# A change to a kernel

A Trainium2 kernel in raw Bass. Each change is traced through the code before it is run; then its result is given, and at the end why.

## The inputs

From the reference program:

~~~python
D_MODEL = 1024
BATCH = 1
SEQ = 256
DEPTH = 2
DEC_BATCH = 8
DEC_SEQ = 16
PAST_LEN = 256
CHUNK = 64
N_HEADS = 16
HEAD_DIM = D_MODEL // N_HEADS
D_FF = 2816
CONV_K = 31
N_A = DEPTH // 2
N_B = DEPTH - N_A
N_SUB = 3
ALPHA = float((2 * DEPTH) ** 0.25)
BETA = float((8 * DEPTH) ** -0.25)
Q_BLOCK = 128
LN_EPS = 1e-5
kernel_name = 'yoco_conformer_fox_stream_step'
_drawn_inputs = setup_inputs
def setup_inputs(seed: int = 0) -> dict:
    key = jax.random.key(seed)
    ks = jax.random.split(key, 40)
    n = lambda i, shape, s: jax.random.normal(ks[i], shape, jnp.float32) * s
    D = D_MODEL
    return {
        'x_prompt': n(0, (BATCH, SEQ, D), 1.0),
        'x_sample': n(1, (DEC_BATCH, DEC_SEQ, D), 1.0),
        'cache_conv': n(2, (N_A, DEC_BATCH, CONV_K - 1, D), 0.5),
        'cache_k': n(3, (DEC_BATCH, PAST_LEN, N_HEADS, HEAD_DIM), 1.0),
        'cache_v': n(4, (DEC_BATCH, PAST_LEN, N_HEADS, HEAD_DIM), BETA),
        'cache_logf': jax.nn.log_sigmoid(3.0 + n(5, (DEC_BATCH, PAST_LEN, N_HEADS), 1.0)),
        'c_prompt': n(6, (BATCH, D), 1.0),
        'c_sample': n(7, (DEC_BATCH, D), 1.0),
        'w_ada': n(8, (DEPTH, D, N_SUB * 3 * D), 0.1 * D ** -0.5),
        'b_ada': n(9, (DEPTH, N_SUB * 3 * D), 0.01),
        'ln_g': 1.0 + n(10, (DEPTH, N_SUB, D), 0.01),
        'ln_b': n(11, (DEPTH, N_SUB, D), 0.01),
        'ffn_w_gate': n(12, (DEPTH, 2, D, D_FF), D ** -0.5),
        'ffn_w_up': n(13, (DEPTH, 2, D, D_FF), D ** -0.5),
        'ffn_w_down': n(14, (DEPTH, 2, D_FF, D), BETA * D_FF ** -0.5),
        'pw1_w': n(15, (N_A, D, 2 * D), D ** -0.5),
        'pw1_b': n(16, (N_A, 2 * D), 0.01),
        'dw_w': n(17, (N_A, CONV_K, D), CONV_K ** -0.5),
        'dw_b': n(18, (N_A, D), 0.01),
        'conv_ln_g': 1.0 + n(19, (N_A, D), 0.01),
        'conv_ln_b': n(20, (N_A, D), 0.01),
        'pw2_w': n(21, (N_A, D, D), BETA * D ** -0.5),
        'pw2_b': n(22, (N_A, D), 0.01),
        'w_ada_kv': n(23, (D, 2 * D), 0.1 * D ** -0.5),
        'b_ada_kv': n(24, (2 * D,), 0.01),
        'w_k': n(25, (D, D), D ** -0.5),
        'w_v': n(26, (D, D), BETA * D ** -0.5),
        'w_f': n(27, (D, N_HEADS), D ** -0.5),
        'b_f': jnp.linspace(1.0, 6.0, N_HEADS, dtype=jnp.float32) + n(28, (N_HEADS,), 0.01),
        'w_q': n(29, (N_B, D, D), D ** -0.5),
        'w_o': n(30, (N_B, D, D), BETA * D ** -0.5),
    }
def setup_inputs(seed=0):
    import zlib
    import numpy as np
    out = dict(_drawn_inputs(seed))
    spreads = {}
    factors = {'cache_logf': 8.0,
     'b_ada': 3.721,
     'pw1_b': 5.351,
     'dw_b': 8.0,
     'conv_ln_g': 8.0,
     'conv_ln_b': 8.0,
     'pw2_b': 7.823,
     'b_ada_kv': 3.964}
    for name, (base, spread) in spreads.items():
        noise = np.random.default_rng([zlib.crc32(name.encode()), seed]).standard_normal(out[name].shape)
        drawn = base * np.exp(spread * noise) if base else spread * noise
        out[name] = __import__('jax').numpy.asarray(drawn.astype(out[name].dtype))
    for name, factor in factors.items():
        out[name] = (out[name] * factor).astype(out[name].dtype)
    return out
~~~

## The kernel

This version passes the check below. Parts that the changes do not touch are left out, as marked.

~~~python
from contextlib import ExitStack
import numpy as np
import concourse.bass as bass
from concourse import mybir
F32 = mybir.dt.float32
F32R = mybir.dt.float32r
ALU = mybir.AluOpType
ACT = mybir.ActivationFunctionType
AX = mybir.AxisListType
P = 128
D = 1024
KT = D // P
SEQ = 256
DB, DS = 8, 16
T = SEQ + DB * DS
FF = 2816
FT = FF // P
PAST = 256
# ... lines 19 to 25 stand in the diff
UR = UROW - 2
NG = 1 + DB
ALPHA = float(4 ** 0.25)
EPS = 1e-5
UNIT = 1024
RING = 4
NB32 = T // 32
DOWN_K = ((0, 8), (8, 7), (15, 7))
def down_parts(dd):
    return DOWN_K if dd == 0 else DOWN_K[::-1]
FFN_UNITS = 2 * FT + 3 * KT
NK = PAST + DS
NEG = -1e30
U_FFN0 = 0
U_PW1 = U_FFN0 + FFN_UNITS
U_PW2 = U_PW1 + 2 * KT
U_FFN1 = U_PW2 + KT
U_K = U_FFN1 + FFN_UNITS
U_V = U_K + KT
U_FFN2 = U_V + KT
# ... lines 46 to 65 left out
_par("dw_b", KT)
_par("dw_rest", REST * KT)
# ... lines 68 to 74 left out
NCUM, NCS = DB * NK + SEQ, DB * NK
# ... lines 76 to 97 left out
def build_program(nc, W, ADA0, ADA, par_d, con_d, x_d, c_d, conv_d, cw_d, kt_d, v_d, lf_d, wf_d,
                  y_o, kT_o, v_o, lf_o, conv_o, nc_d):
    with ExitStack() as ctx:
        place = [(nc.sbuf_base + 31) // 32 * 32]
        def at(name, shape, offset, dt=F32):
            return nc.alloc_sbuf_tensor_at(name, shape, dt, offset=offset)
        def sb(name, shape, dt=F32):
            n = int(np.prod(shape[1:])) * 4
            o = place[0]
            place[0] += (n + 31) // 32 * 32
            return at(name, shape, o, dt)
        def sem(name):
            return ctx.enter_context(nc.semaphore(name))
        xa = sb("xa", [P, KT, T])
        z = sb("z", [P, KT, T])
        hH = sb("hH", [P, KT, T], F32R)
        hL = sb("hL", [P, KT, T], F32R)
        raw = sb("raw", [P, RING, UNIT])
        wH = sb("wH", [P, RING, UNIT], F32R)
        wL = sb("wL", [P, RING, UNIT], F32R)
        araw = sb("araw", [P, 2, 2, 512])
        hid = place[0]
        hidH = sb("hidH", [P, FT, T], F32R)
        hidL = sb("hidL", [P, FT, T], F32R)
        BLK = KT * T * 4
        land = at("land", [P, FIRST_CHUNKS, 2, 4, 256], hid)
        h32 = at("h32", [P, KT, T], hid + 3 * BLK)
        uF = at("uF", [P, KT, UW], hid)
        taps4 = at("taps4", [P, 2, QUADS + 1, P], hid + 4 * KT * UW)
        o4 = hid + 4 * KT * UW + 8 * (QUADS + 1) * P
        conv_in = at("conv_in", [P, KT, DB, HIST], o4)
        u4 = at("u4", [P, 3, 4, UW], o4)
        u4_tail = at("u4_tail", [P, 2, UW], o4 + 48 * UW)
        conv_st = at("conv_st", [P, KT - 1, HIST * NG], o4)
        assert o4 + 4 * KT * DB * HIST <= hid + 3 * BLK and o4 + 4 * (KT - 1) * HIST * NG <= hid + 3 * BLK
        assert o4 + 56 * UW <= hid + 2 * FT * T * 4
        kvH = at("kvH", [P, KT, T], hid, F32R)
        kvL = at("kvL", [P, KT, T], hid + BLK, F32R)
        kv32 = at("kv32", [P, KT, T], hid + 2 * BLK)
        kF = at("kF", [P, KT, T], hid + 3 * BLK)
        vS = at("vS", [P, 3, D], hid + 4 * BLK)
        hH_off = hH.manual_sbuf_range[0]
        lfA = at("lfA", [H, NCUM], hH_off)
        lfS = lfA[:, 0:DB * NK].rearrange("h (b n) -> h b n", b=DB)
        lfP = lfA[:, DB * NK:NCUM]
        hL_off = hL.manual_sbuf_range[0]
        piece_at = {"raw": araw, "H": at("gapH", [P, 3, 2, 512], hH_off), "L": at("gapL", [P, 3, 2, 512], hL_off),
                    "Z": at("gapZ", [P, 2, 2, 512], z.manual_sbuf_range[0] + 4096),
                    "D": at("gapD", [P, 6, 2, 512], hid), "E": at("gapE", [P, 4, 2, 512], hid + 4 * BLK)}
        lf_l = at("lf_l", [H, T], hL_off)
        lf_m = at("lf_m", [H, T], hL_off + 4 * T)
        lf_e = at("lf_e", [H, T], hL_off + 8 * T)
        lf_g = at("lf_g", [H, T], hL_off + 12 * T)
        lf_n = at("lf_n", [H, T], hL_off + 16 * T)
        q32 = at("q32", [P, KT, T], hid)
        KA = at("KA", [P, KT, SEQ], hid + 12288)
        VA = at("VA", [P, 2, D], hid + 20480)
        qP = at("qP", [P, 2, 2, SEQ], hid + 28672)
        Kn = at("Kn", [P, KT, DB * DS], araw.manual_sbuf_range[0])
        KTb = at("KTb", [P, 2, KT, PAST], hid + 32768)
        Vb = at("Vb", [P, 2, 2, D], hid + 49152)
# ... lines 159 to 166 left out
        qbd = sb("qbd", [P, 2, KT, 2 * DS])
        u4_own = sb("u4_own", [P, UW])
        u4_low = at("u4_low", [P, UW], craw.manual_sbuf_range[0])
        assert craw.manual_sbuf_range[0] + 4 * UW <= u4_own.manual_sbuf_range[0]
# ... lines 171 to 180 left out
        epS = sb("epS", [P, 2, DB * DS])
        zs = sb("zs", [P, T])
        rstd = sb("rstd", [P, T])
        mS = sb("mS", [P, T])
        vC = sb("vC", [P, 3, NB32])
        cS = sb("cS", [P, T])
# ... lines 187 to 197 left out
        ncX, ncXL = at("ncX", [P, NCX], sqs.manual_sbuf_range[0]), at("ncXL", [P, NCX], rstd.manual_sbuf_range[0])
        ncXH = at("ncXH", [P, NCX], mS.manual_sbuf_range[0], F32R)
# ... lines 200 to 202 left out
        tapsT = at("tapsT", [P, QUADS, P], tmp.manual_sbuf_range[0])
        sg_off = sg.manual_sbuf_range[0]
        conv_end = at("conv_end", [P, HIST * NG], sg_off)
        prS = [at("prS0", [P, NK], sg_off), at("prS1", [P, 512], sg_off + 4 * NK), at("prS2", [P, NK], hid + 65536),
# ... lines 207 to 209 left out
        gap_c = [at(f"gapC{i}", [P, 2, 512], offset) for i, offset in enumerate(
            (tmp.manual_sbuf_range[0], hid + 4 * KT * UW, o4 + 32 * UW, o4 + 32 * UW + 4096))]
        assert tmp.manual_sbuf_range[0] + 4096 <= zs.manual_sbuf_range[0]
        z0R = at("z0R", [P, T], cS.manual_sbuf_range[0], F32R)
        wfR = at("wfR", [P, KT, 3, H], hid + 65536, F32R)
# ... lines 215 to 217 left out
        bank = [ctx.enter_context(nc.psum_tensor(f"bank{i}", [P, 512], F32)) for i in range(8)]
        MEAN, VAR, ADB = bank[6], bank[4], bank[7]
        def pcol(name, c=0, n=1):
            a = PAR[name][0]
            return par[:, bass.ds(a + c, n)]
        par_in, wf_in, con_in, c_in, convc_in, lf_in, conv_out = (sem(n) for n in (
            "par_in", "wf_in", "con_in", "c_in", "convc_in", "lf_in", "conv_out"))
        x_in = [sem(f"x_in{i}") for i in range(4)]
        quarter_in = [sem(f"quarter_in{i}") for i in range(4)]
        land_in = [sem(f"land_in{i}") for i in range(FIRST_CHUNKS)]
        w_in = [sem(f"w_in{i}") for i in range(RING)]
        w_hi = sem("w_hi")
        w_lo = sem("w_lo")
        w_used = sem("w_used")
        piece_in = {p: sem(f"{p}_in") for p in ("raw0", "raw1", "Z0", "Z1", *GAP_B, *GAP_C, *GAP_E, *GAP_F, "H0", "H1", "D0", "D1")}
        a0_mm, a0_tv, a0_mod = (sem(n) for n in ("a0_mm", "a0_tv", "a0_mod"))
        a_mm, a_tv, a_mod = (sem(n) for n in ("a_mm", "a_tv", "a_mod"))
        cact_ok, scaled_par, zeroed = sem("cact_ok"), sem("scaled_par"), sem("zeroed")
        z_ready = sem("z_ready")
        c_mm, cs_done, xc_done, xcp_done, y0_done, z0_round = (sem(n) for n in (
            "c_mm", "cs_done", "xc_done", "xcp_done", "y0_done", "z0_round"))
        sq_done, sqs_done, ys_done, mean_ok, var_ok = (sem(n) for n in (
            "sq_done", "sqs_done", "ys_done", "mean_ok", "var_ok"))
        ms_done, sd_done = sem("ms_done"), sem("sd_done")
        vr_done, zc_done, zn_done = (sem(n) for n in ("vr_done", "zc_done", "zn_done"))
        mt_done, moments_done, root_done = (sem(n) for n in ("mt_done", "moments_done", "root_done"))
        ab0_done, ab_done, hp_done, hs1_done, hs_done, hh_done, hl_done, xa_done = (sem(n) for n in (
            "ab0_done", "ab_done", "hp_done", "hs1_done", "hs_done", "hh_done", "hl_done", "xa_done"))
        sm_done = sem("sm_done")
        gm_done = sem("gm_done")
        ep1_done = sem("ep1_done")
        sg_done, prod, hidh, hidl = (sem(n) for n in ("sg_done", "prod", "hidh", "hidl"))
# ... lines 250 to 256 stand in the diff
        kv_out, nc_out, fin_out = sem("kv_out"), sem("nc_out"), sem("fin_out")
        nc_parts, conr_done, ncp_in, ncs_in, ncr_done, ncx_in, ncx_out = (sem(n) for n in (
            "nc_parts", "conr_done", "ncp_in", "ncs_in", "ncr_done", "ncx_in", "ncx_out"))
        q_done, qp_done, qbd_done, nc_zero = (sem(n) for n in ("q_done", "qp_done", "qbd_done", "nc_zero"))
        ka_in, va_in, kn_in = sem("ka_in"), sem("va_in"), sem("kn_in")
        sk_in, sv_in = ([sem(f"{n}{i}") for i in range(2)] for n in ("sk_in", "sv_in"))
        turn_mm, turned = sem("turn_mm"), sem("turned")
        s_mm, nm_done, p_done, ri_done, pn_done, t_mm, pt_done, pv_mm, pv_free = (sem(n) for n in (
            "s_mm", "nm_done", "p_done", "ri_done", "pn_done", "t_mm", "pt_done", "pv_mm", "pv_free"))
        y_done = sem("y_done")
        TAP_PLACE = ((0, 0), (1, 0), (0, 1), (1, 1), (0, 2), (2, 0), (0, 3), (1, 2))
        GATE_VEC = [V_L0 + 2, V_L0 + 5, V_L0 + 8, V_L1 + 2, V_L1 + 5, V_L1 + 8]
        MODS = [(-1, 0, V_L0, False), (0, 1, V_L0 + 3, False), (2, 2, V_L0 + 6, False),
                (3, 3, V_KV, True), (3, 3, V_L1, False), (4, 4, V_L1 + 3, False), (5, 5, V_L1 + 6, False)]
        LAST_MEANS, LAST_BANKS = 3, (0, 1, 2, 3, 7)
        VECTOR_STREAMS = 1
        FIRST_STREAMS = {0: 1, 2: 2, 3: 3, 4: 5, 5: 6}
        M_S0, M_S1, M_PW2, M_S2, M_KV, M_S3, M_S4, M_O, M_S5 = range(9)
        FFN_M = [M_S0, M_S2, M_S3, M_S5]
# ... lines 276 to 284 left out
        B_CONV, B_CONV_GAP, B_PW2_GAP, B_O_GAP = 9, (10, 11, 12), (13, 14, 15), (34, 35)
        def streams(ap):
            return ap.rearrange("p k (b t) -> p k b t", b=DB)
# ... lines 288 to 291 left out
        def window(ap, q):
            return (ap[:, q:q + SEQ],
                    ap[:, HIST + SEQ:UROW].rearrange("p (b t) -> p b t", b=DB)[:, :, q:q + DS])
        def sums_before(n):
            return sum(SUMMED[:n]) - 3 * n
        def tiles_before(n):
            return sums_before(n) + sum(m in ROUNDED for m in range(n))
        def over_tokens(ap, k):
            return ap.unsqueeze(3).to_broadcast([P, k, DB, DS])
        def piece_tile(place):
            if place in GAP_C:
                return gap_c[int(place[-1])][:]
            return piece_at[place[:-1]][:, int(place[-1])]
        def eaten(q):
            return 2 + q + 1
        def last_in(places, s):
            return eaten(max(4 * b + kq for b in s for kq in range(4) if PLACES[b][kq][0] in places))
        def shifted_tile(d, g):
            if d % 4 < 3:
                return u4[:, d % 4, g]
            return (u4_own[:], u4_tail[:, 0], u4_tail[:, 1], u4_low[:])[g]
        def shifted_rows(queue, d, t):
# ... lines 314 to 319 stand in the diff
        def load_taps(queue, d):
            queue.dma_start(tap_tile(d), cw_d[d].rearrange("p (q c) -> p q c", q=QUADS))\
                .then_inc(taps_in[TAP_PLACE[d][0]], 16)
        block = ctx.enter_context(nc.Block())
        @block.sync
        def _(sp):
            def w_unit(n, slot, wait=True):
                if wait:
                    sp.wait_ge(w_lo, n - (RING - 1))
                sp.dma_start(raw[:, slot, :], W[n]).then_inc(w_in[slot], 16)
            def w_units(n, count, wait=True):
                for j in range(count):
                    w_unit(n + j, j % RING, wait)
            def piece(s, kq):
                place, before = PLACES[s][kq], PIECE_USES[4 * s + kq][1]
                if before is not None and place in LOOP4:
                    sp.wait_ge(a_mm, eaten(before))
                sp.dma_start(piece_tile(place), ADA[4 * s + kq]).then_inc(piece_in[place], 16)
            def loop_piece(s, kq):
                sp.wait_ge(a_mm, 4 * s + kq - 1)
                sp.dma_start(piece_tile(LOOP4[kq]), ADA[4 * s + kq]).then_inc(piece_in[LOOP4[kq]], 16)
            def ffn(fi):
# ... lines 342 to 356 left out
                if n_up:
                    w_units(u + 2 * RING, RING)
                    for kq in range(4):
                        w_unit(u + 3 * RING + kq, kq)
                        if kq == 2:
                            mi, e = Z_FREE[fi]
                            sp.wait_ge(hp_done, KT * mi + KT)
                            sp.wait_ge(xa_done, KT * e + KT)
# ... lines 365 to 418 left out
            def conv_tile(d):
                sp.wait_ge(u_done, 2 + d + 1)
                if d > 3:
                    sp.wait_ge(cv_mm, d - 3)
                for t in range(2):
                    shifted_rows(sp, d, t)
                if 2 < d < KT - 1:
                    sp.wait_ge(cv_mm, d - 2)
# ... lines 427 to 430 left out
            piece(B_CONV, 0)
            piece(B_CONV, 1)
            for i in range(4):
# ... lines 434 to 437 left out
                if i == 2:
                    piece(B_CONV, 2)
                    piece(B_CONV, 3)
# ... lines 441 to 447 left out
            sp.wait_ge(cv_mm, KT - 2)
            piece(B_CONV_GAP[2], 0)
            sp.wait_ge(cv_mm, KT - 1)
# ... lines 451 to 453 left out
            sp.wait_ge(hist_ok, 4)
            sp.dma_start(conv_o[:, 0:KT - 1], conv_st[:]).then_inc(conv_out, 16)
            sp.dma_start(conv_o[:, KT - 1], conv_end[:]).then_inc(conv_out, 16)
# ... lines 457 to 484 left out
            def new_v(b):
                sp.dma_start(Vn[P - DS:P, b % 2], v_o[SEQ + DS * b:SEQ + DS * b + DS, :]).then_inc(sv_in[b % 2], 16)
# ... lines 487 to 506 left out
            for b in range(2, DB + 1):
                if b < DB:
# ... lines 509 to 528 left out
        def _(pool):
            g = nc.gpsimd
            def center(n, q):
                pool.wait_ge(cs_done, n + 1)
                if q == 2:
                    pool.wait_ge(xa_done, KT * (n + (n == 0)))
                if q == 0:
                    g.tensor_tensor(z[:, 0, :], z[:, 0, :], cS[:], ALU.subtract).then_inc(y0_done, 1)
                else:
                    ks = slice(2 * q, 2 * q + 2)
                    g.tensor_tensor(xa[:, ks, :], xa[:, ks, :], cS[:].unsqueeze(1).to_broadcast([P, 2, T]),
                                    ALU.subtract).then_inc(xcp_done, 1)
            def add_tile(n, k):
                pool.wait_ge(z_ready, 2 + KT * n + k + 1)
# ... lines 543 to 585 left out
            def residual(e):
                for k in range(KT):
                    c, first = e * KT + k, 0
                    if e == 1:
                        first = SEQ
                        g.tensor_scalar(xa[:, k, 0:SEQ], z[:, k, 0:SEQ], gA[:, c:c + 1], bP[:, k:k + 1],
                                        ALU.mult, ALU.add)
                    g.tensor_scalar(xa[:, k, first:T], z[:, k, first:T], gA[:, c:c + 1], bA[:, c:c + 1],
                                    ALU.mult, ALU.add).then_inc(xa_done, 1)
            modulate(0)
            pool.wait_ge(scaled_par, 1)
            residual(0)
            sums(0)
            modulate(1)
            pool.wait_ge(convc_in, 16)
            g.memset(uF[:, :, 0:HIST], 0.0).then_inc(hist_ok, 1)
            g.memset(uF[:, :, UROW:UW], 0.0).then_inc(hist_ok, 1)
            for k in range(KT):
                op = g.tensor_copy(uF[:, k, HIST + SEQ:UROW].rearrange("p (b t) -> p b t", b=DB)[:, :, 0:HIST],
                                   conv_in[:, k])
# ... lines 606 to 625 stand in the diff
            sums(3)
            modulate(3)
            pool.wait_ge(f_mm, 1)
            pool.wait_ge(hl_done, 8 * M_KV + 8)
            modulate(4)
            residual(3)
            sums(4)
            modulate(5)
            residual(4)
            def block_q(b):
                for hh in range(2):
                    rows = slice(HD * hh, HD * hh + HD)
                    g.tensor_copy(qbd[rows, b % 2, :, DS * hh:DS * hh + DS],
                                  q32[rows, :, SEQ + DS * b:SEQ + DS * b + DS]).then_inc(qbd_done, 1)
                    pool.wait_ge(qbd_done, 2 * b + hh + 1)
            def pair_q(i):
                for hh in range(2):
                    rows = slice(HD * hh, HD * hh + HD)
                    g.tensor_copy(qP[rows, i % 2, hh, :], q32[rows, i, 0:SEQ]).then_inc(qp_done, 1)
# ... lines 645 to 649 left out
            pool.wait_ge(xa_done, 5 * KT)
# ... lines 651 to 667 left out
        def _(act):
            a = nc.scalar
            def refill(n, slot):
                act.wait_ge(w_used, n - (RING - 1))
                act.wait_ge(w_in[slot], landed(n, slot))
                a.activation(wH[:, slot, :], raw[:, slot, :], ACT.Copy).then_inc(w_hi, 1)
            def first_quarter(p):
                cols = slice(256 * p, 256 * p + 256)
                act.wait_ge(quarter_in[p], 16)
                a.activation(wH[:, :, cols], raw[:, :, cols], ACT.Copy).then_inc(w_hi, 1)
            def landed(n, slot):
                return 4 * n - 4 * slot
            def shift(n):
                if n in ROUNDED:
                    act.wait_ge(z_ready, 2 + KT * n + 1)
                    a.activation(z0R[:], z[:, 0, :], ACT.Copy).then_inc(z0_round, 1)
                act.wait_ge(c_mm, n + 1)
                a.activation(cS[:], MEAN[:, 0:T], ACT.Copy, scale=float(KT)).then_inc(cs_done, 1)
            def square(n, k):
                if k == 0:
                    act.wait_ge(y0_done, n + 1)
                else:
                    act.wait_ge(z_ready, 2 + KT * n + k + 1)
# ... lines 691 to 695 left out
            def mean_square(n, following=None):
                act.wait_ge(mt_done, n + 1)
                a.activation(mS[:], MEAN[:, 0:T], ACT.Copy).then_inc(ms_done, 1)
                if n == 6:
                    a.activation(cS[:], MEAN[:, 0:T], ACT.Copy, scale=-1.0).then_inc(ms_done, 1)
# ... lines 701 to 704 left out
            def split_h(m, mi, src, dst):
# ... lines 706 to 709 left out
                for k0, nk in PARTS:
# ... lines 711 to 727 left out
                    a.activation(dst[:, k0:k0 + nk, :], src[:, k0:k0 + nk, :], ACT.Copy).then_inc(hh_done, nk)
            def ffn(fi):
                u = FFN_U[fi]
                def gate_up(i):
                    for j in range(2):
# ... lines 733 to 739 left out
                        a.activation(hidH[:, f, :], tmp[:, j, :], ACT.Copy).then_inc(hidh, 1)
                n_ln = FFN_LN[fi]
                gate_up(0)
                if fi == 0:
                    act.wait_ge(con_in, 32)
                    a.activation(conR[:, 0:P], ident, ACT.Copy)
                    a.activation(conR[:, P:N_ROUND], conS[:], ACT.Copy)
                    a.activation(conR[:, N_ROUND:N_ROUND + 1], con[:, C_ONES:C_ONES + 1], ACT.Copy)\
# ... lines 748 to 751 left out
                for dd in range(KT):
# ... lines 753 to 758 left out
                    if dd == 0:
                        shift(n_ln)
# ... lines 761 to 769 left out
            split_h(M_S1, 1, h32, hH)
            act.wait_ge(hl_done, 8 * M_S1 + 8)
            for d in range(KT):
                j, n = d % 2, U_PW1 + 2 * d
                if d == 4:
                    shift(1)
                refill(n + RING, 2 * j)
                act.wait_ge(w_used, n + 2)
                act.wait_ge(u_done, d + 1)
                a.activation(sg[:, j, :], bank[2 * j + 1][:, 0:T], ACT.Sigmoid,
                             bias=pcol("pw1_b", KT + d)).then_inc(sig_done, 1)
                refill(n + RING + 1, 2 * j + 1)
                act.wait_ge(u_done, 2 + d + 1)
                if d > 3:
                    act.wait_ge(cv_mm, d - 3)
                shifted_rows(act, d, 2)
                if d == KT - 1:
                    act.wait_ge(cv_mm, KT - 3)
                    load_taps(act, KT - 2)
                shifted_rows(act, d, 3)
# ... lines 790 to 795 stand in the diff
            a.preload_act_table(ACT.Sqrt)
            mean_square(1, ACT.Silu)
            act.wait_ge(a_mm, last_in("H", B_CONV_GAP))
            for k0, nk in PARTS:
                act.wait_ge(zn_done, KT * 1 + k0 + nk)
                for k in range(k0, k0 + nk):
                    a.activation(h32[:, k, :], z[:, k, :], ACT.Silu, bias=pcol("cln_b", k),
                                 scale=pcol("cln_g", k)).then_inc(silu_done, 1)
                act.wait_ge(silu_done, k0 + nk)
                a.activation(hH[:, k0:k0 + nk, :], h32[:, k0:k0 + nk, :], ACT.Copy).then_inc(hh_done, nk)
            def projected(u, n_ln):
                for d in range(KT):
                    if d > 1:
                        square(n_ln, d - 1)
                    if d == KT - 1:
                        a.preload_act_table(ACT.Sqrt)
                    refill(u + RING + d, d % RING)
                    if d == 1:
                        shift(n_ln)
                        square(n_ln, 0)
# ... lines 816 to 823 left out
            a.activation(wfR[:, :, 0:2, :], wf[:].unsqueeze(2).to_broadcast([P, KT, 2, H]), ACT.Copy).then_inc(gate_parts, 1)
            for i in range(2):
                if i == 1:
                    act.wait_ge(f_mm, 1)
                    a.activation(lf_t[:], bank[6][2 * H:3 * H, 0:T], ACT.Copy).then_inc(gate_parts, 1)
# ... lines 829 to 833 left out
                for j in range(RING):
                    n = U_K + RING * i + j
                    act.wait_ge(w_used, n + 1)
                    a.activation(kF[:, RING * i + j, :], bank[j][:, 0:T], ACT.Copy).then_inc(kf_done, 1)
# ... lines 838 to 840 left out
            for half in range(2):
# ... lines 842 to 844 left out
                for t in range(3):
                    a.activation(vS[:, t, half * 512:(half + 1) * 512], bank[4 * half + t][:, :], ACT.Copy)\
                        .then_inc(vs_done, 1)
            act.wait_ge(ncx_in, 16)
            a.activation(ncXH[:], ncX[:], ACT.Copy).then_inc(nc_parts, 1)
# ... lines 850 to 852 left out
            def query(k):
                act.wait_ge(w_used, U_Q + k + 1)
                a.activation(q32[:, k, :], bank[k if k < RING else 7 - k % 2][:, 0:T], ACT.Copy, scale=HD ** -0.5)                    .then_inc(q_done, 1)
# ... lines 856 to 866 left out
            def evac_t(n):
                kind, _ = JOBS[n]
                for half in range(2):
                    w = 2 * width(kind, half) if kind == "p" else 3 * P
                    act.wait_ge(t_mm, 2 * n + half + 1)
                    a.activation(PT[:, half, 0:w], bank[4 + half][:, 0:w], ACT.Copy).then_inc(pt_done, 1)
# ... lines 873 to 876 left out
            a.activation(ncA[:, NCS:], ncR[:, NCS:], ACT.Copy).then_inc(ncr_done, 1)
            query(RING)
            query(RING + 1)
            for n in range(NJ + 1):
# ... lines 881 to 884 left out
                if n == 0:
# ... lines 886 to 888 left out
                    a.activation(ncA[:, 0:NCS], ncR[:, 0:NCS], ACT.Copy).then_inc(ncr_done, 1)
                if 0 <= n - 4 < RING:
                    refill(U_O + n - 4, n - 4)
            act.wait_ge(turned, DB)
            for k0, nk in PARTS:
                if k0 == 4:
                    act.wait_ge(pv_free, NJ)
                a.activation(hH[:, k0:k0 + nk, :], z[:, k0:k0 + nk, :], ACT.Copy).then_inc(hh_done, nk)
# ... lines 897 to 899 left out
            for k in range(KT):
                c = 6 * KT + k
                act.wait_ge(zn_done, KT * 6 + k + 1)
                op = a.activation(z[:, k, :], z[:, k, :], ACT.Identity, bias=pcol("ln_b", c), scale=pcol("ln_g", c))
# ... lines 904 to 906 left out
        def _(dve):
# ... lines 908 to 913 left out
            def refill(n, slot):
                dve.wait_ge(w_hi, n + 1)
                v.tensor_tensor(wL[:, slot, :], raw[:, slot, :], wH[:, slot, :].bitcast(F32), ALU.subtract)\
                    .then_inc(w_lo, 1)
            def modulation(s, bank=ADB):
                dve.wait_ge(a_mm, 4 * s + 6)
                dve.wait_ge(a_mod, s + 1)
                v.transpose(adaT[:].rearrange("p m c -> p (m c)"), bank[:, 0:P]).then_inc(a_tv, 1)
                dve.wait_ge(a_tv, s + 2)
                k = 2 * FIRST_CHUNKS + 4 * s
                v.tensor_tensor(mods[:, bass.ds(k, 4), :], adaT[:, :, 0:NG],
                                pcol("b_ada", k, 4).unsqueeze(2).to_broadcast([P, 4, NG]), ALU.add).then_inc(a_mod, 1)
            def first_modulation(p):
# ... lines 927 to 933 left out
                v.tensor_tensor(mods[:, k:k + 2, :], adaT[:, 0:2, 0:NG],
                                pcol("b_ada", k, 2).unsqueeze(2).to_broadcast([P, 2, NG]), ALU.add).then_inc(a0_mod, 1)
            def center(n, k0, nk):
                dve.wait_ge(cs_done, n + 1)
                v.tensor_tensor(xa[:, k0:k0 + nk, :], xa[:, k0:k0 + nk, :],
                                cS[:].unsqueeze(1).to_broadcast([P, nk, T]), ALU.subtract).then_inc(xc_done, 1)
            def normalise(n, h=None, gap=(), second=bank[5]):
                def mean_out(k0, nk):
                    ks = slice(k0, k0 + nk)
                    v.tensor_tensor(z[:, ks, :], z[:, ks, :],
                                    mS[:].unsqueeze(1).to_broadcast([P, nk, T]), ALU.subtract)\
                        .then_inc(zc_done, nk)
                def scaled(k0, nk):
                    ks = slice(k0, k0 + nk)
                    dve.wait_ge(zc_done, KT * n + k0 + nk)
                    v.tensor_tensor(z[:, ks, :], z[:, ks, :],
                                    rstd[:].unsqueeze(1).to_broadcast([P, nk, T]), ALU.mult).then_inc(zn_done, nk)
# ... lines 951 to 957 left out
                v.tensor_tensor(vC[:, 1], vT[:, :, 0], vC[:, 0], ALU.subtract).then_inc(vr_done, 1)
# ... lines 959 to 963 left out
                v.transpose(rstd[:].rearrange("p (b c) -> p b c", c=32),
# ... lines 965 to 986 left out
                else:
                    mean_out(2, 1)
                    scaled(2, 1)
                    for k in range(LAST_MEANS, KT):
                        dve.wait_ge(c_mm, 7 + k - LAST_MEANS + 1)
                        v.tensor_tensor(z[:, k, :], bank[LAST_BANKS[k - LAST_MEANS]][:, 0:T], rstd[:], ALU.mult)\
                            .then_inc(zn_done, 1)
                for s, out in zip(gap, (ADB, second, MEAN)):
                    modulation(s, out)
# ... lines 996 to 1004 left out
            def prepare_first(pair):
# ... lines 1006 to 1009 left out
                shift, scale = mods[:, 2 * pair:2 * pair + 2, :], mods[:, KT + 2 * pair:KT + 2 * pair + 2, :]
                gg = pcol("ln_g", 2 * pair, 2).unsqueeze(2).to_broadcast([P, 2, NG])
                bb = pcol("ln_b", 2 * pair, 2).unsqueeze(2).to_broadcast([P, 2, NG])
                step(v.scalar_tensor_tensor(Am[:, 0, ks], scale, 1.0, gg, ALU.add, ALU.mult))
                step(v.scalar_tensor_tensor(Bm[:, 0, ks], scale, 1.0, bb, ALU.add, ALU.mult))
                v.tensor_tensor(Bm[:, 0, ks], Bm[:, 0, ks], shift, ALU.add).then_inc(ab0_done, 1)
            def prepare(mi):
                _, e, vec, _ = MODS[mi]
                dve.wait_ge(a_mod, 1 + 2 * (vec + 2) - FIRST_CHUNKS // 2)
                shift, scale = mods[:, KT * vec:KT * vec + KT, :], mods[:, KT * vec + KT:KT * vec + 2 * KT, :]
                gg = pcol("ln_g", e * KT, KT).unsqueeze(2).to_broadcast([P, KT, NG])
                bb = pcol("ln_b", e * KT, KT).unsqueeze(2).to_broadcast([P, KT, NG])
                step(v.scalar_tensor_tensor(Am[:, mi % 2], scale, 1.0, gg, ALU.add, ALU.mult))
                step(v.scalar_tensor_tensor(Bm[:, mi % 2], scale, 1.0, bb, ALU.add, ALU.mult))
                v.tensor_tensor(Bm[:, mi % 2], Bm[:, mi % 2], shift, ALU.add).then_inc(ab_done, 1)
# ... lines 1025 to 1029 left out
            def rest(m, src, hi, lo, k0, nk):
                ks = slice(k0, k0 + nk)
                dve.wait_ge(hh_done, KT * m + k0 + nk)
                v.tensor_tensor(lo[:, ks, :], src[:, ks, :], hi[:, ks, :].bitcast(F32), ALU.subtract)\
# ... lines 1034 to 1043 left out
            def add_residual(r, d, src, par2, bias=None):
# ... lines 1045 to 1051 left out
                if bias is None:
                    v.tensor_tensor(epS[:, par2].rearrange("p (b t) -> p b t", b=DB),
                                    src[:, SEQ:T].rearrange("p (b t) -> p b t", b=DB),
                                    G[:, d, 1:NG].unsqueeze(2).to_broadcast([P, DB, DS]), ALU.mult)\
                        .then_inc(ep1_done, 1)
                else:
                    v.scalar_tensor_tensor(epS[:, par2].rearrange("p (b t) -> p b t", b=DB),
                                           src[:, SEQ:T].rearrange("p (b t) -> p b t", b=DB), bias,
                                           G[:, d, 1:NG].unsqueeze(2).to_broadcast([P, DB, DS]),
                                           ALU.add, ALU.mult).then_inc(ep1_done, 1)
                dve.wait_ge(ep1_done, KT * r + d + 1)
                v.tensor_tensor(z[:, d, SEQ:T], epS[:, par2], xa[:, d, SEQ:T], ALU.add).then_inc(z_ready, 1)
            def ffn(fi):
                u, (s, n_up, n_down) = FFN_U[fi], FFN_ADA[fi]
                r, n_ln = FFN_SUB[fi], FFN_LN[fi]
                def gate_up(i):
                    for j in range(2):
# ... lines 1069 to 1076 left out
                        v.tensor_tensor(hidL[:, f, :], tmp[:, j, :], hidH[:, f, :].bitcast(F32), ALU.subtract)\
                            .then_inc(hidl, 1)
                gate_up(0)
                if n_up:
                    with dve.Fori(0, n_up) as i:
                        gate_up(2 * i + 1)
                        gate_up(2 * i + 2)
                        modulation(s + i)
# ... lines 1085 to 1088 left out
                dve.wait_ge(xa_done, KT * (r + 1))
                for dd in range(KT):
# ... lines 1091 to 1097 left out
                    if dd in (2, 4) and dd // 2 <= n_down:
                        modulation(s + n_up + dd // 2 - 1)
# ... lines 1100 to 1114 left out
            dve.sem_inc(z_ready, 2)
            dve.sem_inc(u_done, 2)
# ... lines 1117 to 1119 left out
            g0, b0 = PAR["ln_g"][0], PAR["ln_b"][0]
            v.tensor_scalar(gA[:], par[:, g0:g0 + 7 * KT], ALPHA, None, ALU.mult)
            v.tensor_scalar(bA[:], par[:, b0:b0 + 7 * KT], ALPHA, None, ALU.mult).then_inc(scaled_par, 1)
            def first_quarter(p):
                cols = slice(256 * p, 256 * p + 256)
                dve.wait_ge(w_hi, p + 1)
                v.tensor_tensor(wL[:, :, cols], raw[:, :, cols], wH[:, :, cols].bitcast(F32), ALU.subtract)\
                    .then_inc(w_lo, 1)
            for pair in range(4):
                if pair == 3:
                    first_quarter(3)
                prepare_first(pair)
                if pair < 3:
                    first_quarter(pair)
                rest(M_S0, h32, hH, hL, 2 * pair, 1)
                rest(M_S0, h32, hH, hL, 2 * pair + 1, 1)
            ffn(0)
            gate(1)
            step(v.tensor_tensor(bP[:], pcol("pw2_b", 0, KT), Gm[:, 1, :, 0], ALU.mult))
# ... lines 1139 to 1156 stand in the diff
                        else:
                            dve.wait_ge(rest_done, 2 * REST * d + 2 * q + part - 1)
                            op = v.scalar_tensor_tensor(acc[part], src, w, acc[part], ALU.mult, ALU.add)
# ... lines 1160 to 1173 stand in the diff
                v.scalar_tensor_tensor(uP, A[:, 0:SEQ], pcol("pw1_b", d), sg[:, j, 0:SEQ], ALU.add, ALU.mult)
                v.scalar_tensor_tensor(uS, A[:, SEQ:T].rearrange("p (b t) -> p b t", b=DB),
                                       pcol("pw1_b", d), sg[:, j, SEQ:T].rearrange("p (b t) -> p b t", b=DB),
                                       ALU.add, ALU.mult).then_inc(u_done, 1)
                refill(n + RING, 2 * j)
# ... lines 1179 to 1190 stand in the diff
                if r > 1:
                    gate(r)
                for mi in PREP[r]:
                    prepare(mi)
                dve.wait_ge(xa_done, KT * (r + 1))
                for d in range(KT):
                    if d == 1:
                        center(n_ln, 1, 1)
                    dve.wait_ge(w_used, u + d + 1)
                    add_residual(r, d, bank[d % RING], d % 2, bias=pcol("pw2_b", d) if with_bias else None)
                    refill(u + RING + d, d % RING)
                    if d in (1, 3, 5):
                        center(n_ln, d + 1, 2)
                normalise(n_ln, NEXT_H[r], gap)
            projected(U_PW2, 1, 2, True, B_PW2_GAP)
            ffn(1)
            dve.wait_ge(gate_parts, 1)
            v.tensor_tensor(wfR[:, :, 2, :], wf[:], wfR[:, :, 0, :].bitcast(F32), ALU.subtract).then_inc(gate_parts, 1)
            for n in range(U_K + RING, U_K + 2 * RING):
# ... lines 1210 to 1217 left out
            step(v.tensor_tensor(lf_n[:], lf_m[:], lf_g[:], ALU.subtract))
# ... lines 1219 to 1221 left out
            step(v.tensor_copy(lfS[:, :, PAST:NK], lf_n[:, SEQ:T].rearrange("h (b t) -> h b t", b=DB)))
            one_row = pcol("ln_g", 0)[0:H, :]
            for b in range(DB):
                v.tensor_tensor_scan(lfS[:, b], one_row.to_broadcast([H, NK]), lfS[:, b], 0.0,
                                     ALU.mult, ALU.subtract).then_inc(ncum_done, 1)
            v.tensor_tensor_scan(lfP, one_row.to_broadcast([H, SEQ]), lf_n[:, 0:SEQ], 0.0,
                                 ALU.mult, ALU.subtract).then_inc(ncum_done, 1)
# ... lines 1229 to 1234 left out
            v.tensor_tensor(ncXL[:], ncX[:], ncXH[:].bitcast(F32), ALU.subtract).then_inc(nc_parts, 1)
# ... lines 1236 to 1270 left out
            def half_refill(n, slot, half):
                cols = slice(512 * half, 512 * half + 512)
                dve.wait_ge(w_hi, n + 1)
                op = v.tensor_tensor(wL[:, slot, cols], raw[:, slot, cols], wH[:, slot, cols].bitcast(F32),
                                     ALU.subtract)
                if half:
                    op.then_inc(w_lo, 1)
            def out_stream(n):
                _, b = JOBS[n]
                dve.wait_ge(turn_mm, b + 1)
                for hh in range(2):
                    rows = slice(HD * hh, HD * hh + HD)
                    src = bank[7][rows, 0:2 * P].rearrange("p (k c) -> p k c", k=KT)
                    op = v.tensor_copy(z[rows, :, SEQ + DS * b:SEQ + DS * b + DS], src[:, :, DS * hh:DS * hh + DS])
# ... lines 1285 to 1291 left out
            dve.wait_ge(xa_done, 5 * KT)
# ... lines 1293 to 1309 left out
        def _(pe):
# ... lines 1311 to 1368 left out
            def shift(n):
# ... lines 1370 to 1375 left out
                else:
                    pe.wait_ge(z_ready, 2 + KT * n + 1)
                    mm(MEAN[:, 0:T], ones, z[:, 0, :], start=True, stop=True).then_inc(c_mm, 1)
            def stats(n, gap=(), second=bank[5]):
# ... lines 1380 to 1383 left out
                for k in range(SUMMED[n] - 1, KT - 1):
                    pe.wait_ge(z_ready, 2 + KT * n + k + 1)
# ... lines 1386 to 1388 left out
                pe.wait_ge(z_ready, 2 + KT * (n + 1))
# ... lines 1390 to 1394 left out
            def ffn(fi):
# ... lines 1396 to 1415 left out
                for dd in range(KT):
                    pe.wait_ge(z_ready, KT * FFN_LN[fi] + dd + 1)
                    for j, (k0, nk) in enumerate(down_parts(dd)):
# ... lines 1419 to 1425 left out
                        if j == 0 and dd == 1:
                            shift(FFN_LN[fi])
# ... lines 1428 to 1466 left out
            def taps(d):
# ... lines 1468 to 1472 left out
                pe.wait_ge(z_ready, 2 + KT + d - 1)
                for part in range(2):
                    for q in range(QUADS):
                        for g in range(4):
                            rows = slice(32 * g, 32 * g + 32)
                            src = window(shifted_tile(d, g), 4 * q)[part]
                            acc = out[rows, 0:SEQ] if part == 0 else \
                                out[rows, SEQ:T].rearrange("p (b t) -> p b t", b=DB)
                            op = mm(acc, weights[:, q, rows], src, start=q == 0, stop=q == QUADS - 1)
                op.then_inc(cv_mm, 1)
            for d in range(KT):
# ... lines 1484 to 1486 left out
                elif d > 1:
                    pe.wait_ge(u_done, d + 1)
                    unit(n, 2 * j, bank[2 * j][:, 0:T], hH, hL)
                    if d == 4:
                        shift(1)
                    unit(n + 1, 2 * j + 1, bank[2 * j + 1][:, 0:T], hH, hL)
                if d in (4, 6):
                    body_piece(B_CONV, d - 4)
                    body_piece(B_CONV, d - 3)
# ... lines 1496 to 1500 left out
            pe.wait_ge(u_done, 2 + KT)
            stats(1, B_CONV_GAP, bank[3])
            pe.wait_ge(u_done, 2 + KT)
            def projected(u, n_ln, m, gap, together):
                lead(u, hH, hL, m, units=together)
                for d in range(together, KT):
                    if d == max(2, together):
                        shift(n_ln)
                    if d >= RING:
                        pe.wait_ge(z_ready, 2 + KT * n_ln + d - RING + 1)
# ... lines 1511 to 1546 left out
            def scores(n):
# ... lines 1548 to 1562 left out
                for half in range(2):
# ... lines 1564 to 1573 left out
                    else:
                        mm(S[:, 0:NK], conR[:, R_SELH + P * half:R_SELH + P * half + P], ncA[:, NK * i:NK * i + NK],
                           start=True, stop=False)
                        mm(S[:, PAST:NK], conR[:, 0:P], conR[:, R_MS:R_MS + DS], start=False, stop=False)
            def stream_scores(n):
                _, i = JOBS[n]
                s = i % 2
                for half in range(2):
# ... lines 1582 to 1585 left out
                    for kk in range(4):
                        op = mm(S[32 * kk:32 * kk + 32, PAST:NK], qbd[:, s, 4 * half + kk, :],
                                Kn[:, 4 * half + kk, DS * i:DS * i + DS], start=False, stop=True)
# ... lines 1589 to 1656 left out
            def last_mean(k):
                mm(bank[LAST_BANKS[k - LAST_MEANS]][:, 0:T], ident, cS[:], start=False, stop=True).then_inc(c_mm, 1)
# ... lines 1659 to 1695 left out
def _tap_blocks(w):
    taps = np.zeros((4 * QUADS, D), np.float32)
    taps[:] = w[:4 * QUADS]
    cw = np.zeros((KT, 4, 32, QUADS, 4, 32), np.float32)
    c = np.arange(32)
    cw[:, :, c, :, :, c] = taps.reshape(QUADS, 4, KT, 4, 32).transpose(4, 2, 1, 0, 3)
    return cw.reshape(KT, P, QUADS * P)
def _constants():
# ... lines 1704 to 1708 left out
    for hf in range(2):
        con[8 * hf + r // DS, C_SELH + P * hf + r] = 1.0
        con[H + 8 * hf + r // DS, C_SELH + P * hf + r] = 1.0
    con[:, C_MP:C_MP + P] = np.where(r[None, :] <= r[:, None], 0.0, NEG)
    con[:, C_MS:C_MS + DS] = np.where(np.arange(DS)[None, :] <= (r % DS)[:, None], 0.0, NEG)
    return con
def kernel(**inputs):
# ... lines 1716 to 1730 left out
    put("dw_b", _cols(i["dw_b"]))
    put("dw_rest", np.concatenate([_cols(i["dw_w"][0][4 * QUADS + q]) for q in range(REST)], 1))
# ... lines 1733 to 1737 left out
    x = np.concatenate([i["x_prompt"].reshape(SEQ, D), i["x_sample"].reshape(DB * DS, D)], 0)
# ... lines 1739 to 1742 left out
    arrays = {
# ... lines 1744 to 1746 left out
        "conv_d": fm(i["cache_conv"][0].reshape(DB * HIST, D)).reshape(P, KT, DB, HIST),
        "cw_d": _tap_blocks(i["dw_w"][0]),
        "kt_d": np.ascontiguousarray(
            i["cache_k"].reshape(DB, PAST, KT, P).transpose(0, 3, 2, 1)),
        "v_d": i["cache_v"].reshape(DB, PAST, D),
# ... lines 1752 to 1754 left out
    outs = {"y_o": (P, KT, T), "kT_o": (P, KT, T), "v_o": (T, D), "lf_o": (H, T), "conv_o": (P, KT, HIST * NG)}
# ... lines 1756 to 1764 left out
    return (y[:SEQ].reshape(1, SEQ, D), y[SEQ:].reshape(DB, DS, D),
            cv[:HIST].reshape(1, 1, HIST, D),
            k[:SEQ].reshape(1, SEQ, H, HD), v[:SEQ].reshape(1, SEQ, H, HD), lf[:SEQ].reshape(1, SEQ, H),
            cv[HIST:].reshape(1, DB, HIST, D),
            k[SEQ:].reshape(DB, DS, H, HD), v[SEQ:].reshape(DB, DS, H, HD), lf[SEQ:].reshape(DB, DS, H))
~~~

## The check

Each version is built for the chip and then run in the instruction-level simulator with its race detector on. The run must end, and the outputs must be finite and agree with the reference within bounds. A version can fail by a data race, a semaphore race, a deadlock, NaN or inf, wrong values, a read of memory that it has not written, or a refusal by the build. The simulator fills memory that was never written with NaN and refuses most reads of bytes that still belong to an earlier tile.

## Change 1, to the kernel above

~~~diff
--- before.py
+++ after.py
@@ -19,7 +19,7 @@
 H, HD = 16, 64
 CK = 31
 HIST = CK - 1
-QUADS = CK // 4
+QUADS = 6
 REST = CK - 4 * QUADS
 UROW = HIST + SEQ + DB * (HIST + DS)
 UW = UROW + 2
@@ -250,7 +250,7 @@
         hist_ok, sig_done, u_done, cv_mm = (sem(n) for n in ("hist_ok", "sig_done", "u_done", "cv_mm"))
         taps_in = [sem(f"taps_in{i}") for i in range(3)]
         u4_in = [sem(f"u4_in{i}") for i in range(4)]
-        silu_done, rest_done = sem("silu_done"), sem("rest_done")
+        silu_done, rest_done, taps_moved = sem("silu_done"), sem("rest_done"), sem("taps_moved")
         kf_done, vs_done, f_mm, lf_chain, ncum_done, lfo_done = (sem(n) for n in (
             "kf_done", "vs_done", "f_mm", "lf_chain", "ncum_done", "lfo_done"))
         gate_parts = sem("gate_parts")
@@ -314,6 +314,8 @@
             for g in range(4):
                 queue.dma_start(shifted_tile(d, g)[32 * t:32 * t + 32, 0:UR], uF[32 * g:32 * g + 32, d, t:t + UR])\
                     .then_inc(u4_in[d % 4], 16)
+        def two_parts(ap):
+            return ap[:, 0:SEQ], ap[:, SEQ:T].rearrange("p (b t) -> p b t", b=DB)
         def tap_tile(d):
             s = TAP_PLACE[d][0]
             return tapsT[:] if s == 2 else taps4[:, s, 0:QUADS]
@@ -606,20 +608,17 @@
             op.then_inc(hist_ok, 1)
             pool.wait_ge(scaled_par, 2)
             residual(1)
+            def shift_taps(d):
+                pool.wait_ge(cs_done, 2)
+                pool.wait_ge(rest_done, 2 * REST * (d + 1))
+                g.tensor_tensor(z[:, d, :], z[:, d, :], cS[:], ALU.subtract).then_inc(taps_moved, 1)
             center(1, 0)
+            shift_taps(1)
             for k in range(1, KT - 1):
+                if k == 1:
+                    shift_taps(2)
                 add_tile(1, k)
                 add_square(1, k)
-                if k == 4:
-                    pool.wait_ge(u_done, 2 + KT)
-                    pool.wait_ge(cv_mm, k + 1)
-                    for d in range(KT):
-                        to = conv_st[:, d] if d < KT - 1 else conv_end[:]
-                        g.tensor_copy(to[:, 0:HIST], uF[:, d, SEQ:SEQ + HIST])
-                        op = g.tensor_copy(
-                            to[:, HIST:].rearrange("p (b t) -> p b t", b=DB),
-                            uF[:, d, HIST + SEQ:UROW].rearrange("p (b t) -> p b t", b=DB)[:, :, DS:DS + HIST])
-                    op.then_inc(hist_ok, 1)
             sums(2)
             modulate(2)
             residual(2)
@@ -790,6 +789,14 @@
                 if d > 3:
                     square(1, d - 4)
             square(1, KT - 4)
+            act.wait_ge(cv_mm, KT - 3)
+            for k in range(KT):
+                to = conv_st[:, k] if k < KT - 1 else conv_end[:]
+                a.activation(to[:, 0:HIST], uF[:, k, SEQ:SEQ + HIST], ACT.Copy)
+                op = a.activation(to[:, HIST:].rearrange("p (b t) -> p b t", b=DB),
+                                  uF[:, k, HIST + SEQ:UROW].rearrange("p (b t) -> p b t", b=DB)[:, :, DS:DS + HIST],
+                                  ACT.Copy)
+            op.then_inc(hist_ok, 1)
             square(1, KT - 3)
             square(1, KT - 2)
             square(1, KT - 1)
@@ -1139,18 +1146,16 @@
             v.tensor_tensor(bP[:], bP[:], bA[:, KT:2 * KT], ALU.add).then_inc(scaled_par, 1)
             dve.wait_ge(hist_ok, 3)
             def rest_taps(d):
-                total = (rstd, mS)[d % 2]
-                acc = (total[:, 0:SEQ], total[:, SEQ:T].rearrange("p (b t) -> p b t", b=DB))
-                shift = (cS[:, 0:SEQ], cS[:, SEQ:T].rearrange("p (b t) -> p b t", b=DB))
-                if d > 0:
+                acc, shift = two_parts(z[:, d]), two_parts(cS[:])
+                dve.wait_ge(xa_done, KT + d + 1)
+                dve.wait_ge(u_done, 2 + d + 1)
+                if d > 2:
                     dve.wait_ge(cs_done, 2)
-                if d > 1:
-                    dve.wait_ge(z_ready, 2 + KT + d - 1)
                 for q in range(REST):
                     w = pcol("dw_rest", KT * q + d)
                     for part in range(2):
                         src = window(uF[:, d], 4 * QUADS + q)[part]
-                        if q == 0 and d == 0:
+                        if q == 0 and d < 3:
                             op = v.tensor_scalar(acc[part], src, w, None, ALU.mult)
                         elif q == 0:
                             op = v.scalar_tensor_tensor(acc[part], src, w, shift[part], ALU.mult, ALU.subtract)
@@ -1160,14 +1165,15 @@
                         op.then_inc(rest_done, 1)
             def conv_out_tile(d):
                 dve.wait_ge(cv_mm, d + 1)
-                dve.wait_ge(xa_done, KT + d + 1)
-                dve.wait_ge(rest_done, 2 * REST * (d + 1))
-                v.scalar_tensor_tensor(z[:, d, :], bank[4 + d % 2][:, 0:T], pcol("dw_b", d), (rstd, mS)[d % 2][:],
+                if 0 < d < 3:
+                    dve.wait_ge(taps_moved, d)
+                else:
+                    dve.wait_ge(rest_done, 2 * REST * (d + 1))
+                v.scalar_tensor_tensor(z[:, d, :], bank[4 + d % 2][:, 0:T], pcol("dw_b", d), z[:, d, :],
                                        ALU.add, ALU.add).then_inc(z_ready, 1)
+            TAPS_AT = {1: 0, 3: 1, 4: 2, 5: 3, 6: 4, 7: 5}
             for d in range(KT):
                 j, n = d % 2, U_PW1 + 2 * d
-                if d > 2:
-                    rest_taps(d - 3)
                 dve.wait_ge(sig_done, d + 1)
                 A = bank[2 * j]
                 uP, uS = window(uF[:, d], HIST)
@@ -1179,12 +1185,13 @@
                 refill(n + RING + 1, 2 * j + 1)
                 if d > 2:
                     conv_out_tile(d - 3)
-            rest_taps(KT - 3)
+                if d in TAPS_AT:
+                    rest_taps(TAPS_AT[d])
+            rest_taps(KT - 2)
             conv_out_tile(KT - 3)
-            rest_taps(KT - 2)
+            rest_taps(KT - 1)
+            modulation(B_CONV)
             conv_out_tile(KT - 2)
-            modulation(B_CONV)
-            rest_taps(KT - 1)
             conv_out_tile(KT - 1)
             normalise(1, (M_PW2, h32, hH, hL), B_CONV_GAP, bank[3])
             def projected(u, r, n_ln, with_bias, gap):
~~~

### Trace

**Step 1. Hunks in order.**
- `QUADS = 6`: was 31 // 4 = 7. `REST` goes 3 → 7. This reaches `taps4`, `tapsT`, `o4`, everything placed from `o4`, `dw_rest`, `_tap_blocks` and the tap matmuls.
- New semaphore `taps_moved`.
- New helper `two_parts`.
- Pool: `shift_taps(1)` and `shift_taps(2)` subtract `cS` from z tiles 1 and 2. The conv-state copies and their waits leave Pool.
- ACT: the conv-state copies arrive before `square(1, KT - 3)`, after `cv_mm` 5, and raise `hist_ok`.
- DVE `rest_taps`: the accumulator becomes `z[:, d]` in place of rstd/mS, with new waits.
- DVE `conv_out_tile`: reads and writes `z[:, d]`, and waits on `taps_moved` for d = 1, 2.
- DVE loop: `TAPS_AT` schedule, new tail order.

**Step 2. Tap coverage.** Quads cover 4 × 6 = 24 taps, and the rest covers `4 * QUADS + q` = 24..30. That is 31 in all. `_tap_blocks` takes `w[:24]` and reshapes it to (6, 4, 8, 4, 32), with 24 × 1024 elements. The window of the last rest tap starts at 30, and 30 + 256 is within `UROW`. The host builds `dw_rest` with 7 × 8 = 56 columns, matching `_par("dw_rest", REST * KT)`. The parameter tile grows by 32 columns, 128 bytes, assuming its unseen shape follows `_par`. Tap arithmetic is consistent.

**Step 3. Layout in bytes from `hid`.** UROW = 30 + 256 + 8·46 = 654 and UW = 656. uF takes 32·656 = 20992. `taps4` is `[P, 2, QUADS + 1, P]`, 7·512 = 3584 bytes per slot: slot 0 at 20992..24576, slot 1 at 24576..28160. `o4` = 28160. BLK = 12288, so h32 starts at 36864. conv_in ends at 35840, conv_st at 28160 + 7560 = 35720, and u4 plus its tail at 28160 + 36736 = 64896. Both asserts hold.

**Step 4. Who else is placed on these offsets?** `gap_c[1]` is at `hid + 4 * KT * UW` = 20992 with shape `[P, 2, 512]`, 4096 bytes: 20992..25088. With the old QUADS one slot was 8·512 = 4096 bytes, so the piece filled slot 0 exactly. Now slot 0 is 3584 bytes, and the piece covers 24576..25088 too, which is `taps4[:, 1, 0]`, quad 0 of slot 1. Does anything live in slot 1 when the piece lands?

**Step 5. Timing of slot 1.** `TAP_PLACE` gives slots 0,1,0,1,0,2,0,1 for d = 0..7. Slot 0 is last read by taps(6), finished at `cv_mm` 7. Slot 1 is last read by taps(7), finished at `cv_mm` 8. On SP the printed lines are `sp.wait_ge(cv_mm, KT - 2)`, `piece(B_CONV_GAP[2], 0)`, then `sp.wait_ge(cv_mm, KT - 1)`, i.e. 7, and lines 451 to 453 are left out. The first wait fits `gap_c[0]`, on tmp, where `tapsT` of d = 5 is free at `cv_mm` 6. The second fits `gap_c[1]` (slot 0 free) and `gap_c[2]`, `gap_c[3]` at `o4 + 20992` and up, in u4 slot 2, which taps(6) reads last. The function `piece` adds a wait only `if ... place in LOOP4`. So on this reading the `gap_c[1]` DMA is released at 7.
PE then runs taps(7), whose first matmuls use q = 0 of slot 1, after a `z_ready` wait. Nothing visible orders the DMA's writes to 24576..25088 against those reads. The `hist_ok` 4 wait comes later on SP and depends only on `cv_mm` 5. A wait for 8 inside 451–453 cannot be excluded, though the old layout had no need for one. This is an unordered write against a read; had it landed first, the d = 7 channels would also be wrong.

**Step 6. Other gap tiles.** `gap_c[3]` ends at 28160 + 20992 + 8192 = 57344, below the end of u4 slot 2 at 59648. They move with `o4`, so no overlap opens there.

**Step 7. ACT conv copies.** conv_st covers u4 slot 0, last read by taps(4); `act.wait_ge(cv_mm, KT - 3)` is 5, which covers it. conv_end lies on sg tile 0, read last by DVE's u for d = 6. ACT has passed `u_done` 2 + 7 + 1 = 10, so uF is complete and sg is free. Only the last op increments; ScalarE's queue is strict FIFO according to the Trainium skill, and the earlier copies precede it. `hist_ok` reaches 3 from Pool (DVE waits 3) and 4 from ACT, ordered through DVE. Clean.

**Step 8. Could the cS waits deadlock?** rest_taps(0) runs at d = 1 and conv_out_tile(0) at d = 3 needs `rest_done` 14. ACT's shift(1) comes at d = 4 before its sigmoid, and PE's shift(1) lies between the d = 4 units; both need z tile 0, done at DVE d = 3. Pool then runs center(1, 0), and shift_taps(1) needs `rest_done` 28, given at DVE d = 3. conv_out_tile(1) at d = 4 waits `taps_moved` 1. shift_taps(2) needs 42, from rest_taps(2) at d = 4, and precedes add_tile(1, 1); conv_out_tile(2) at d = 5 waits for 2. rest_taps(3) at d = 5 waits `cs_done` 2, already reached. The tail gives `rest_done` 14·7 and 14·8 before tiles 6 and 7. Progress is assured on these lines.

**Step 9. In-place z.** `dve.wait_ge(xa_done, KT + d + 1)` puts the first overwrite after residual(1)'s read of that tile. The chained wait 14d + 2q + part − 1 covers the previous same-part write: at d = 3, q = 1, part 0 it asks for 43, the q = 0 part 0 increment. For d = 1, 2 the raw sum minus `cS` from Pool equals what the other tiles get through `shift`. The subtraction is SBUF-only and legal on Pool. The squares of tiles 1 to 7 and the tile adds wait for `z_ready`; the square of tile 0 waits for `y0_done`.

**Step 10. Removed Pool waits.** `u_done` 10 and `cv_mm` 5 guarded only the moved copies. Pool's remaining visible work there uses `z_ready`, so their loss opens nothing seen.

**Step 11. Weighing.** The in-place accumulation and the moved copies look sound. The layout change is the weak point: shrinking the tap slot to 3584 bytes lets the 4096-byte `gap_c[1]` run into slot 1 while taps(7) may still read it. The race detector is expected to report this DMA write against the PE read. The doubt is the omitted lines 451 to 453.

Verdict before the run: it fails with a data race (chance of passing: 12 in 100).

### Result

The version failed with a data race.

~~~text
RaceCondition: Single-core race (core 0)
WRITE(gapC1_139) without proper synchronization with prior op WRITE(taps4_62) that updates taps_in1 to 48, but this WRITE only waited on taps_in1 >= 32. Both are SDMA packets (numbered per (queue, engine) ring, over the whole run, in the order their producers registered them): prior is packets on HWDGE queue of SP (qSPDynamicHW) engines 0,1,2,3,4,5,6,7,8,9,10,11,12,13,14,15 (#216 on engine 0); current is packets on HWDGE queue of SP (qSPDynamicHW) engines 0,1,2,3,4,5,6,7,8,9,10,11,12,13,14,15 (#234 on engine 0): same ring (engine 0), but no packet from #216 up to (not including) #234 carries D [cut]
Prior Instruction I-508 :  SP DMACopy wait:S[cv_mm]>=4 out=[dt.float32@taps4_62_set+896:[[1792, 128], [1, 768]]] in=[dt.float32@cw_d_set+688128:[[768, 128], [1, 768]]] queue=qSPDynamicHW mode=Copy oob_is_err=True cce_op=AluOpType.bypass single_packet=False ant_dge_precooked=True  update:S[taps_in1]+=16
Current Instruction I-533 :  SP DMACopy wait:S[cv_mm]>=7 out=[dt.float32@gapC1_139_set:[[1024, 128], [1, 1024]]] in=[dt.float32@ADA_set+6422528:[[1024, 128], [1, 1024]]] queue=qSPDynamicHW mode=Copy oob_is_err=True cce_op=AluOpType.bypass single_packet=False ant_dge_precooked=True  update:S[C1_in]+=16
~~~

## Trying a fix

Steps 4 and 5 found it: `gapC1_139` spans 20992..25088 and overruns slot 1 at 24576, where I-508 loads quad 0 for d = 7 (`taps_in1` 48); I-533 waits only `cv_mm` 7. The cut message pairs two writes. Each slot must again span 4096 bytes.

~~~diff
--- before.py
+++ after.py
@@ -124,6 +124,6 @@
         h32 = at("h32", [P, KT, T], hid + 3 * BLK)
         uF = at("uF", [P, KT, UW], hid)
-        taps4 = at("taps4", [P, 2, QUADS + 1, P], hid + 4 * KT * UW)
-        o4 = hid + 4 * KT * UW + 8 * (QUADS + 1) * P
+        taps4 = at("taps4", [P, 2, QUADS + 2, P], hid + 4 * KT * UW)
+        o4 = hid + 4 * KT * UW + 8 * (QUADS + 2) * P
         conv_in = at("conv_in", [P, KT, DB, HIST], o4)
         u4 = at("u4", [P, 3, 4, UW], o4)
~~~

With eight quads per slot, slot 1 starts at 25088, where `gapC1` ends. `o4` returns to 29184: `conv_in` ends exactly at 36864 and `u4_tail` at 65920, so both asserts hold as in the passing version. `tap_tile` still takes six quads. The risk is a second fault among the in-place z sums or the ACT copies, which the early stop may have hidden; their printed waits look complete. Chance of passing: 82 in 100.

The patched version passed the check.

The run confirms that the repair passes the check; it was not run on a chip. The patch cures the fault: piece and slot 1 no longer overlap, and no wait is added. It gives up the smaller tap slots and leaves two quads of each unused. "Each slot must again span 4096 bytes" is too strong: moving `gap_c[1]` clear of live data would also do. The printed code shows no second place to mend.

## Why change 1 failed

The rule is that, without a wait that covers the earlier one's completion, a later DMA write is not ordered after an earlier DMA write, even within one ring. The Trainium skill's DMA page agrees: sharing an engine or queue does not order two DMAs, and only the full completion count shows that the earlier data has landed.

In the original kernel the lines needed no order. The slot was 4096 bytes, so the piece ended where slot 1 began.

A chip could be harmed (not run): the later landing decides whether taps or piece survive, and taps(7) likely also races with the piece when it reads quad 0.

The trace in hindsight. Steps 4 and 5 decided it, with the byte ranges and the release at `cv_mm` 7. The false step is 11: "expected to report this DMA write against the PE read"; the reported pair is two SP DMA writes. The PE read is likely a second hazard of the same overlap, and the patched version removes it too. Step 5 looked at the PE read and did not consider the load of d = 7. It also rested on left-out lines 451 to 453; the message shows that no wait there orders the piece after that load.

To carry over. When a constant that sizes a buffer changes, recompute in bytes every other tile placed over the same memory, and for each new overlap check the DMA loads of the neighbouring slot as well as its readers.
